# A change to a kernel

A Trainium2 kernel in raw Bass. Each change is traced through the code before it is run; then its result is given, and at the end why.

## The inputs

From the reference program:

~~~python
D_MODEL = 1024
BATCH = 1
SEQ = 256
DEPTH = 2
N_MIXERS = 3
N_ATTN_LAYERS = len(range(0, DEPTH, N_MIXERS))
N_CONV_LAYERS = len(range(1, DEPTH, N_MIXERS))
N_SGU_LAYERS = len(range(2, DEPTH, N_MIXERS))
ATTN_HEADS = 8
ATTN_HEAD_DIM = D_MODEL // (2 * ATTN_HEADS)
Q_BLOCK = 128
REL_BUCKETS = 32
REL_MAX_DIST = 128
CONV_WIDTH = 3
SGU_CHUNK = 128
SGU_GROUPS = 8
SGU_GROUP_DIM = D_MODEL // SGU_GROUPS
PEER_HEADS = 8
PEER_NKEYS = 128
PEER_EXPERTS = PEER_NKEYS * PEER_NKEYS
PEER_KEY_DIM = 256
PEER_HALF = PEER_KEY_DIM // 2
PEER_TOPK = 16
PEER_TOKEN_BLOCK = 128
EPS = 1e-6
kernel_name = "hybrid_diffattn_shortconv_gmlp_peer"
F32 = jnp.float32
_drawn_inputs = setup_inputs
def setup_inputs(seed: int = 0) -> dict:
    key = jax.random.key(seed)
    ks = iter(jax.random.split(key, 32))
    D = D_MODEL
    NA, NC, NS = N_ATTN_LAYERS, N_CONV_LAYERS, N_SGU_LAYERS
    DH = ATTN_HEAD_DIM
    def nrm(shape, scale):
        return jax.random.normal(next(ks), shape, F32) * scale
    return {
        "x": nrm((BATCH, SEQ, D), 1.0),
        "rel_bias": nrm((REL_BUCKETS, ATTN_HEADS), 0.5),
        "norm_mix": 1.0 + nrm((DEPTH, D), 0.02),
        "norm_ffn": 1.0 + nrm((DEPTH, D), 0.02),
        "attn_w_qkv": nrm((NA, D, 3 * D), D ** -0.5),
        "attn_q_gain": 1.0 + nrm((NA, DH), 0.02),
        "attn_k_gain": 1.0 + nrm((NA, DH), 0.02),
        "attn_lam_q1": nrm((NA, DH), 0.1),
        "attn_lam_k1": nrm((NA, DH), 0.1),
        "attn_lam_q2": nrm((NA, DH), 0.1),
        "attn_lam_k2": nrm((NA, DH), 0.1),
        "attn_sub_gain": 1.0 + nrm((NA, 2 * DH), 0.02),
        "attn_w_o": nrm((NA, D, D), D ** -0.5),
        "conv_w_in": nrm((NC, D, 3 * D), D ** -0.5),
        "conv_w": nrm((NC, CONV_WIDTH, D), CONV_WIDTH ** -0.5),
        "conv_w_out": nrm((NC, D, D), D ** -0.5),
        "sgu_w_in": nrm((NS, D, 2 * D), D ** -0.5),
        "sgu_v_gain": 1.0 + nrm((NS, D), 0.02),
        "sgu_w_s": nrm((NS, SGU_GROUPS, SGU_CHUNK, SGU_CHUNK), SGU_CHUNK ** -0.5),
        "sgu_b_s": 1.0 + nrm((NS, SGU_GROUPS, SGU_CHUNK), 0.02),
        "sgu_w_out": nrm((NS, D, D), D ** -0.5),
        "peer_w_q": nrm((DEPTH, D, PEER_HEADS * PEER_KEY_DIM), D ** -0.5),
        "peer_keys": nrm((DEPTH, PEER_HEADS, 2, PEER_NKEYS, PEER_HALF), PEER_HALF ** -0.5),
        "peer_u": nrm((DEPTH, PEER_EXPERTS, D), D ** -0.5),
        "peer_v": nrm((DEPTH, PEER_EXPERTS, D), 0.25),
    }
def setup_inputs(seed=0):
    import zlib
    import numpy as np
    out = dict(_drawn_inputs(seed))
    spreads = {}
    factors = {'attn_lam_q2': 2.799, 'attn_lam_k2': 5.201, 'attn_lam_k1': 2.87}
    for name, (base, spread) in spreads.items():
        noise = np.random.default_rng([zlib.crc32(name.encode()), seed]).standard_normal(out[name].shape)
        drawn = base * np.exp(spread * noise) if base else spread * noise
        out[name] = __import__('jax').numpy.asarray(drawn.astype(out[name].dtype))
    for name, factor in factors.items():
        out[name] = (out[name] * factor).astype(out[name].dtype)
    return out
~~~

## The kernel

This version passes the check below. Parts that the changes do not touch are left out, as marked.

~~~python
import math
from contextlib import ExitStack
import numpy as np
import concourse.bass as bass
from concourse import mybir
F32 = mybir.dt.float32
U32 = mybir.dt.uint32
I32 = mybir.dt.int32
ALU = mybir.AluOpType
ACT = mybir.ActivationFunctionType
AX = mybir.AxisListType
P = 128
D = 1024
SEQ = 256
DEPTH = 2
KT = D // P
HEADS = 8
DH = 64
BUCKETS = 32
MAX_DIST = 128
PH = 8
TOPK = 16
NKEYS = 128
EXPERTS = NKEYS * NKEYS
# ... lines 25 to 30 stand in the diff
EPS = 1e-6
LAM_INIT = 0.8 - 0.6 * math.exp(-0.3 * 0)
FAR = 383
GELU_C = math.sqrt(2.0 / math.pi)
LOW = -3.0e38
# ... lines 36 to 46 left out
def stage_uses(n):
    layer, block = divmod(n, 2)
    pp = [f"in{c}" for c in range(6)]
    tt = ["x0", "x1"]
# ... lines 51 to 79 stand in the diff
        self.number = {key: i for i, key in enumerate(order)}
    def bank(self, *key):
        return self.banks[self.number[key] % 2]
    def read_sem(self, *key):
        return self.read[self.number[key] % 2]
    def written_sem(self, *key):
        return self.written[self.number[key] % 2]
    def times(self, *key):
        return self.number[key] // 2
def build(nc, x, rel_bias, norm_mix, norm_ffn, w_qkv, q_gain, k_gain, lam_q1, lam_k1, lam_q2, lam_k2,
          sub_gain, w_o, conv_w_in, conv_w, conv_w_out, peer_w_q, peer_keys, peer_u, peer_v, one_hot, out):
    with ExitStack() as ctx:
        def sb(name, shape, dt=F32):
            return ctx.enter_context(nc.sbuf_tensor(name, shape, dt))
        def psum(name):
            return ctx.enter_context(nc.psum_tensor(name, [P, 512], F32))
        def sem(name):
            return ctx.enter_context(nc.semaphore(name))
        bias_dram = nc.dram_tensor("bias_by_distance", (HEADS, FAR + 1), F32, kind="Internal").ap()
        h = sb("h", [P, 2, D])
        xn = sb("xn", [P, D])
        xf = sb("xf", [P, 2, D])
        xT = sb("xT", [P, KT, P])
        yT = sb("yT", [P, KT, P])
        gain_mix = sb("gain_mix", [P, D])
        gain_ffn = sb("gain_ffn", [P, D])
        ident = sb("ident", [P, P])
        reverse = sb("reverse", [P, P])
        wring = sb("wring", [P, 2, KT * CHUNK])
        rows = sb("rows", [P, 3 * D])
        kT = sb("kT", [P, HEADS * SEQ + 16])
        vrows = sb("vrows", [P, 2, D])
        qTa = sb("qTa", [P, HEADS, P])
        bias = sb("bias", [P, HEADS, SEQ])
        ex = sb("ex", [P, 8, SEQ])
        attn = sb("attn", [P, 4, SEQ])
        aT = sb("aT", [P, 2, 4, P])
        scratch = sb("scratch", [P, 2 * D])
        qT = sb("qT", [P, 4, P])
        keysT = sb("keysT", [P, 2 * PH, NKEYS])
        score = sb("score", [P, 4, NKEYS])
        cand = sb("cand", [P, 2, TOPK, TOPK])
        pick = sb("pick", [P, 2, TOPK * TOPK])
        top = sb("top", [P, 2 * PH, TOPK])
# ... lines 124 to 131 stand in the diff
        row_f = sb("row_f", [P, 2, 2 * TOPK])
        idx_f = sb("idx_f", [P, 2 * TOPK])
        idx = sb("idx", [P, WINDOWS * SLOTS], U32)
        idx_now = sb("idx_now", [P, 2, 4 * GROUP], U32)
        gates = sb("gates", [P, WINDOWS * SLOTS])
# ... lines 137 to 139 left out
        root = sb("root", [P, 32])
        root_t = sb("root_t", [P, 32])
        mx = sb("mx", [P, 8])
        sums = sb("sums", [P, 8])
# ... lines 144 to 147 left out
        subg = sb("subg", [P, P])
# ... lines 149 to 170 left out
        pp, tt, ss = pools["pp"], pools["tt"], pools["ss"]
        loads = [(n, *what) for n in range(WINDOWS) for what in stage_loads(n)]
        load_no = {key: i for i, key in enumerate(loads)}
        x_in = [sem("x_in0"), sem("x_in1")]
        gains_in = [sem("gains_in0"), sem("gains_in1")]
# ... lines 176 to 178 left out
        w_in = [sem("w_in0"), sem("w_in1")]
        ident_made = sem("ident_made")
        consts_made = sem("consts_made")
        xn_ready = sem("xn_ready")
        qk_ready = sem("qk_ready")
        logit_max = sem("logit_max")
        exps = sem("exps")
        attn_ready = sem("attn_ready")
        y_ready = sem("y_ready")
        yT_ready = sem("yT_ready")
        z_ready = sem("z_ready")
        score_used = sem("score_used")
        idx_ready = sem("idx_ready")
        best_ready = sem("best_ready")
        best_exp = sem("best_exp")
# ... lines 194 to 215 left out
        zT = kT[:, 0:KT * (SEQ + 2)].rearrange("p (c t) -> p c t", c=KT)
        kTh = kT[:, 0:HEADS * SEQ].rearrange("p (h t) -> p h t", h=HEADS)
# ... lines 218 to 223 left out
        def copied(eng, pool, *keys):
            for key in keys:
                eng.wait_ge(pool.read_sem(*key), pool.times(*key) + 1)
        def written(eng, pool, *key):
            eng.wait_ge(pool.written_sem(*key), pool.times(*key) + 1)
        block = ctx.enter_context(nc.Block())
# ... lines 230 to 258 left out
        def _(pool):
# ... lines 260 to 278 left out
            def quarter_windows(pair, first):
                for q in range(2):
                    pool.wait_ge(idx_ready, 2 * pair + (q + 1))
                    if not first:
                        for r in range(RING):
                            pool.wait_ge(v_in[r], 16 * 16 * pair + 128 * (q - 2) + 128)
                    nc.gpsimd.tensor_copy(idx_now[:, q, :], idx[:, bass.ds(64 * pair + 32 * q, 32)]).then_inc(idx_copied, 1)
                    pool.wait_ge(idx_copied, 2 * pair + (q + 1))
# ... lines 287 to 296 left out
            for j in range(GROUP):
                last = WINDOWS * SLOTS - GROUP + j
                gather(v_dram, ring_v, v_used, v_in, last, False, 64 - GROUP + j)
        @block.tensor
        def _(pe):
            def take(pool, *key):
                if pool.times(*key):
                    pe.wait_ge(pool.read_sem(*key), pool.times(*key))
                return pool.bank(*key)
            def project(n, what, c, src):
                i = load_no[(n, what, c)]
                pe.wait_ge(w_in[i % 2], 16 * (i // 2 + 1))
                use = f"{what}{c}"
                bank = take(pp, n, use)
                for k in range(KT):
                    mm = nc.tensor.matmul(bank[:, :], src[:, k, :], wslot(i)[:, k, :], start=(k == 0), stop=(k == KT - 1))
                mm.then_inc(pp.written_sem(n, use), 1)
            def transpose4(n, use, tiles):
                bank = take(tt, n, use)
# ... lines 316 to 416 stand in the diff
                tt.written_sem("start", "convw"), 1)
# ... lines 418 to 438 stand in the diff
                    src = pool.bank(n, use)[:, :]
# ... lines 440 to 493 stand in the diff
                nc.scalar.activation(gelu_e[:, :], gelu_b[:, :], ACT.Exp, scale=-2.0 * GELU_C).then_inc(gelu_exp, 1)
                act.wait_ge(weight_ready, s + 1)
                for j in range(GROUP):
                    if not (isinstance(s, int) and s == 0):
                        act.wait_ge(v_used, s * GROUP + (j + 1 - GROUP))
                    nc.scalar.activation(diag[:, j, :], ident[:, :], ACT.Copy, scale=weight[:, j:j + 1]).then_inc(diag_ready, 1)
            act.dma_start(h[:, 1, :], x_dram[1]).then_inc(x_in[1], 16)
            act.dma_start(gain_ffn[:, :], norm_ffn[0:1, :].partition_broadcast(P)).then_inc(gains_in[0], 16)
# ... lines 502 to 509 left out
            for dst, src in small:
                act.dma_start(dst, src).then_inc(small_in, 16)
            act.wait_ge(lam_sum, 2)
            nc.scalar.activation(lam_s[:, :], lam_s[:, :], ACT.Exp).then_inc(lam_exp, 1)
            act.wait_ge(consts_made, 4)
            act.dma_start(bias_dram, bias_rows[:, :]).then_inc(bias_out, 16)
# ... lines 516 to 532 stand in the diff
            done = [0]
            def link(ins):
                done[0] += 1
                ins.then_inc(dve_step, 1)
                dve.wait_ge(dve_step, done[0])
            def rms(src3, count, dim):
                sq = scratch[:, 0:count * dim].rearrange("p (c d) -> p c d", d=dim)
                link(nc.vector.tensor_tensor(sq, src3, src3, ALU.mult))
                link(nc.vector.tensor_reduce(stat[:, 0:count], sq, AX.X, ALU.add))
                link(nc.vector.tensor_scalar(stat[:, 0:count], stat[:, 0:count], 1.0 / dim, EPS, ALU.mult, ALU.add))
                v, y, t = stat[:, 0:count], root[:, 0:count], root_t[:, 0:count]
                link(nc.vector.tensor_scalar(y.bitcast(U32), v.bitcast(U32), 1, None, ALU.logical_shift_right))
                link(nc.vector.tensor_scalar(y.bitcast(U32), y.bitcast(U32), -1.0, float(0x5F3759DF), ALU.mult, ALU.add))
                for _ in range(3):
                    link(nc.vector.tensor_tensor(t, y, y, ALU.mult))
                    link(nc.vector.tensor_tensor(t, t, v, ALU.mult))
                    link(nc.vector.tensor_scalar(t, t, -0.5, 1.5, ALU.mult, ALU.add))
                    link(nc.vector.tensor_tensor(y, y, t, ALU.mult))
            def norm(b, gain, dst):
# ... lines 552 to 554 left out
                dve.sem_inc(xn_ready, 1)
            def finish(window):
                b = window % 2
                dve.wait_ge(v_used, SLOTS * (window + 1))
                for half in range(2):
                    hh = h[:, b, half * 512:(half + 1) * 512]
                    link(nc.vector.tensor_tensor(hh, hh, acc[half][:, :], ALU.add))
# ... lines 562 to 591 stand in the diff
                a = scratch[:, 0:D].rearrange("p (c t) -> p c t", c=KT)
                t = scratch[:, D:2 * D].rearrange("p (c t) -> p c t", c=KT)
                for w in range(3):
                    tap = cw[:, w * KT:(w + 1) * KT].unsqueeze(2).to_broadcast([P, KT, P])
                    link(nc.vector.tensor_tensor(a if w == 0 else t, zT[:, :, b * P + w:b * P + w + P], tap, ALU.mult))
                    if w:
# ... lines 598 to 626 stand in the diff
                    link(nc.vector.tensor_tensor(cand[:, j, :, :], s0, s1, ALU.add))
                flat = [cand[:, j, :, :].rearrange("p a c -> p (a c)") for j in range(2)]
                top16(flat, [best[:, 2 * c + j, :] for j in range(2)], [pos[:, j * TOPK:(j + 1) * TOPK] for j in range(2)])
# ... lines 630 to 640 left out
                    link(nc.vector.tensor_reduce(row_f[:, side_no, :], one, AX.X, ALU.add))
                link(nc.vector.tensor_scalar(idx_f[:, :], row_f[:, 0, :], float(NKEYS), float(layer * EXPERTS), ALU.mult, ALU.add))
                link(nc.vector.tensor_tensor(idx_f[:, :], idx_f[:, :], row_f[:, 1, :], ALU.add))
# ... lines 644 to 696 stand in the diff
                        hh = h[:, b, c * CHUNK:(c + 1) * CHUNK]
# ... lines 698 to 714 stand in the diff
                dve.wait_ge(gelu_step, s * 5 + 1)
                nc.vector.scalar_tensor_tensor(out=gelu_b[:, :], in0=gelu_a[:, :], scalar=1.0, in1=dots[:, :],
                                               op0=ALU.add, op1=ALU.mult).then_inc(gelu_arg, 1)
                nc.vector.tensor_tensor(dots_g[:, :], dots[:, :], gates[:, bass.ds(s * GROUP, GROUP)], ALU.mult).then_inc(gelu_step, 1)
                dve.wait_ge(gelu_exp, s + 1)
                nc.vector.tensor_scalar(gelu_e[:, :], gelu_e[:, :], 1.0, None, ALU.add).then_inc(gelu_step, 1)
# ... lines 721 to 723 left out
                if not fresh:
                    dve.wait_ge(diag_ready, s * GROUP)
                nc.vector.tensor_tensor(weight[:, :], gelu_e[:, :], dots_g[:, :], ALU.mult).then_inc(gelu_step, 1)
                dve.wait_ge(gelu_step, s * 5 + 5)
                dve.sem_inc(weight_ready, 1)
# ... lines 729 to 732 left out
            dve.sem_inc(consts_made, 1)
            link(nc.vector.tensor_scalar(qg[:, 0:1], qg[:, 0:1], DH ** -0.5, None, ALU.mult))
            dve.sem_inc(consts_made, 1)
            link(nc.vector.tensor_scalar(subg[:, :], subg[:, :], 1.0 - LAM_INIT, None, ALU.mult))
            for i in range(2):
                pair = lam4[:, 2 * i, :]
                link(nc.vector.tensor_tensor(pair, pair, lam4[:, 2 * i + 1, :], ALU.mult))
                link(nc.vector.tensor_reduce(lam_s[:, i:i + 1], pair, AX.X, ALU.add))
                dve.sem_inc(lam_sum, 1)
# ... lines 742 to 746 left out
            dve.sem_inc(tt.read_sem("start", "convw"), 1)
            written(dve, tt, "start", "bias")
# ... lines 749 to 765 stand in the diff
        'peer_keys', 'peer_u', 'peer_v']
def kernel(**inputs):
# ... lines 768 to 780 left out
~~~

## The check

Each version is built for the chip and then run in the instruction-level simulator with its race detector on. The run must end, and the outputs must be finite and agree with the reference within bounds. A version can fail by a data race, a semaphore race, a deadlock, NaN or inf, wrong values, a read of memory that it has not written, or a refusal by the build. The simulator fills memory that was never written with NaN and refuses most reads of bytes that still belong to an earlier tile. The race detector takes semaphore waits and drains, with what follows from them, as order. Queue order serves between TensorE's matmuls and transposes, except in the row-tile case below; on another engine it does not order a compute instruction's write after an earlier compute instruction's read, whatever the distance. It also counts as data races, when nothing orders them, two engines on one PSUM bank and 32-partition quadrant, reads included; two matmuls from different row tiles of one tiling mode into one bank and quadrant; and two Pool instructions in which different Q7 cores both read or both write the same 16 partitions, the cores being counted from each operand's start partition. A wait on an engine's compute instruction covers its earlier compute instructions. Most reads of SBUF or PSUM bytes last written under another tensor's name are refused, padding included.

## Change 1, to the kernel above

~~~diff
--- before.py
+++ after.py
@@ -25,6 +25,8 @@
 SLOTS = PH * TOPK
 GROUP = 8
 GROUPS = SLOTS // GROUP
+TICKS = 2 * GROUPS
+LATE = 6
 RING = 4
 WINDOWS = DEPTH * (SEQ // P)
 CHUNK = 512
@@ -51,29 +53,24 @@
     ss = []
     if n == 0:
         tt += [f"spread{c}" for c in range(4)]
+    tt += ["q0", "q1", "k0", "k1"] if layer == 0 else ["z0", "z1", "g0", "g1"]
+    if block == 0:
+        tt += [f"keys{c}" for c in range(4)]
     if layer == 0:
-        tt += ["q0", "q1", "k0", "k1"]
         for c in range(2):
             ss += [f"logits{pair}{m}" for pair in (2 * c, 2 * c + 1) for m in range(2)]
             tt += [f"attn{c}{kb}" for kb in range(block + 1)]
             pp += [f"pv{c}"]
         tt += ["y0", "y1"]
-    else:
-        tt += ["z0", "z1", "g0", "g1"]
     pp += ["out0", "out1"]
     tt += ["f0", "f1"]
-    if block == 0:
-        tt += [f"keys{c}" for c in range(4)]
-    for c in range(4):
-        pp += [f"wq{c}"]
-        tt += [f"qt{c}"]
-        ss += [f"score{c}"]
+    pp += [f"wq{c}" for c in range(4)]
+    tt += [f"qt{c}" for c in range(4)]
+    ss += [f"score{c}" for c in range(4)]
     return pp, tt, ss
 def stage_loads(n):
-    loads = [("in", c) for c in range(6)] + [("out", c) for c in range(2)]
-    if n % 2 == 0:
-        loads += [("keys", 0)]
-    return loads + [("wq", c) for c in range(4)]
+    keys = [("keys", 0)] if n % 2 == 0 else []
+    return [("in", c) for c in range(6)] + keys + [(what, c) for what, cs in (("out", 2), ("wq", 4)) for c in range(cs)]
 class Pool:
     def __init__(self, banks, written, read, order):
         self.banks, self.written, self.read = banks, written, read
@@ -124,8 +121,8 @@
         top_i = sb("top_i", [P, 2 * PH, TOPK], U32)
         top_f = sb("top_f", [P, 2 * PH, TOPK])
         best = sb("best", [P, PH, TOPK])
-        best_e = sb("best_e", [P, PH, TOPK])
-        best_s = sb("best_s", [P, PH])
+        best_e = sb("best_e", [P, 2, TOPK])
+        best_s = sb("best_s", [P, 2])
         pos = sb("pos", [P, 2 * TOPK], U32)
         pos2 = sb("pos2", [P, 2, 2 * TOPK], U32)
         pos_f = sb("pos_f", [P, 2, 2 * TOPK])
@@ -316,101 +313,117 @@
                 for j, tile in enumerate(tiles):
                     t = nc.tensor.transpose(bank[:, j * P:(j + 1) * P], tile, ident[:, :])
                 t.then_inc(tt.written_sem(n, use), 1)
-            def side(n, g):
+            def tiles(src, first):
+                return [src[:, (first + j) * P:(first + j + 1) * P] for j in range(4)]
+            def logits(n, pair):
+                nk = (n + 1) * P
+                for m in range(2):
+                    use = f"logits{pair}{m}"
+                    bank = take(ss, n, use)
+                    for i in range(2):
+                        mm = nc.tensor.matmul(bank[:, i * SEQ:i * SEQ + nk], qTa[m * DH:(m + 1) * DH, 2 * pair + i, :],
+                                              kTh[m * DH:(m + 1) * DH, 2 * pair + i, 0:nk], start=True, stop=True)
+                    mm.then_inc(ss.written_sem(n, use), 1)
+            def turn_attention(n, c):
+                pe.wait_ge(attn_ready, 2 * n + c + 1)
+                for kb in range(n + 1):
+                    transpose4(n, f"attn{c}{kb}", [attn[:, i, kb * P:(kb + 1) * P] for i in range(4)])
+            def mix_values(n, c):
+                copied(pe, tt, *((n, f"attn{c}{kb}") for kb in range(n + 1)))
+                copied(pe, pp, *((m, f"in{k}") for m in range(n + 1) for k in (4, 5)))
+                bank = take(pp, n, f"pv{c}")
+                for i in range(4):
+                    head = 4 * c + i
+                    for kb in range(n + 1):
+                        mm = nc.tensor.matmul(bank[:, i * P:(i + 1) * P], aT[:, kb, i, :],
+                                              vrows[:, kb, head * P:(head + 1) * P], start=(kb == 0), stop=(kb == n))
+                mm.then_inc(pp.written_sem(n, f"pv{c}"), 1)
+            def side(n, q):
                 layer, b = divmod(n, 2)
-                if g == 1:
+                if q == 2:
                     pe.wait_ge(xn_ready, 2 * n + 1)
                     for c in range(2):
-                        transpose4(n, f"x{c}", [xn[:, (4 * c + j) * P:(4 * c + j + 1) * P] for j in range(4)])
-                if g == 3 and n == 0:
+                        transpose4(n, f"x{c}", tiles(xn, 4 * c))
+                if 2 <= q <= 7:
+                    if q == 2:
+                        copied(pe, tt, (n, "x0"), (n, "x1"))
+                    project(n, "in", q - 2, xT)
+                if q == 5 and n == 0:
                     pe.wait_ge(bias_in, 16)
                     pe.wait_ge(ident_made, 2)
                     for c in range(4):
                         bank = take(tt, n, f"spread{c}")
                         nc.tensor.matmul(bank[:, :], reverse[:, :], ex[:, 2 * c:2 * c + 2, :].rearrange("p h k -> p (h k)"),
                                          start=True, stop=True).then_inc(tt.written_sem(n, f"spread{c}"), 1)
-                chunks = {1: [0], 2: [1, 2], 3: [3, 4], 4: [5]}
-                for c in chunks.get(g, []):
-                    copied(pe, tt, (n, "x0"), (n, "x1"))
-                    project(n, "in", c, xT)
-                if g == 4 and layer == 0:
+                if q == 8 and layer == 0:
                     pe.wait_ge(qk_ready, n + 1)
-                    for part, at in (("q", 0), ("k", D)):
+                    for part, first in (("q", 0), ("k", KT)):
                         for c in range(2):
-                            transpose4(n, f"{part}{c}", [rows[:, at + (4 * c + j) * P:at + (4 * c + j + 1) * P] for j in range(4)])
-                if g == 4 and layer == 1:
+                            transpose4(n, f"{part}{c}", tiles(rows, first + 4 * c))
+                if q == 9 and layer == 1:
                     pe.wait_ge(z_ready, b + 1)
-                    for part, at in (("z", D), ("g", 0)):
+                    for part, first in (("z", KT), ("g", 0)):
                         for c in range(2):
-                            transpose4(n, f"{part}{c}", [rows[:, at + (4 * c + j) * P:at + (4 * c + j + 1) * P] for j in range(4)])
-                if g in (5, 6) and layer == 0:
-                    c = g - 5
-                    nk = (b + 1) * P
-                    copied(pe, tt, *((n, f"{part}{k}") for part in "qk" for k in range(2)))
-                    for pair in (2 * c, 2 * c + 1):
-                        for m in range(2):
-                            use = f"logits{pair}{m}"
-                            bank = take(ss, n, use)
-                            for i in range(2):
-                                mm = nc.tensor.matmul(bank[:, i * SEQ:i * SEQ + nk], qTa[m * DH:(m + 1) * DH, 2 * pair + i, :],
-                                                      kTh[m * DH:(m + 1) * DH, 2 * pair + i, 0:nk], start=True, stop=True)
-                            mm.then_inc(ss.written_sem(n, use), 1)
-                    pe.wait_ge(attn_ready, 2 * n + c + 1)
-                    for kb in range(b + 1):
-                        transpose4(n, f"attn{c}{kb}", [attn[:, i, kb * P:(kb + 1) * P] for i in range(4)])
-                    copied(pe, tt, *((n, f"attn{c}{kb}") for kb in range(b + 1)))
-                    copied(pe, pp, (n, "in4"), (n, "in5"))
-                    bank = take(pp, n, f"pv{c}")
-                    for i in range(4):
-                        head = 4 * c + i
-                        for kb in range(b + 1):
-                            mm = nc.tensor.matmul(bank[:, i * P:(i + 1) * P], aT[:, kb, i, :],
-                                                  vrows[:, kb, head * P:(head + 1) * P], start=(kb == 0), stop=(kb == b))
-                    mm.then_inc(pp.written_sem(n, f"pv{c}"), 1)
-                if g == 7:
+                            transpose4(n, f"{part}{c}", tiles(rows, first + 4 * c))
+                if layer == 0:
+                    if q in (9, 10, 12, 13):
+                        if q == 9:
+                            copied(pe, tt, *((n, f"{part}{k}") for part in "qk" for k in range(2)))
+                        logits(n, {9: 0, 10: 1, 12: 2, 13: 3}[q])
+                    if q in (13, 16):
+                        turn_attention(n, (q - 13) // 3)
+                    if q in (14, 17):
+                        mix_values(n, (q - 14) // 3)
+                if q == 19 and layer == 0:
+                    pe.wait_ge(y_ready, n + 1)
+                    for c in range(2):
+                        transpose4(n, f"y{c}", tiles(rows, 4 * c))
+                out_at = 19 if layer == 0 else 12
+                if q == out_at:
                     if layer == 0:
-                        pe.wait_ge(y_ready, n + 1)
-                        for c in range(2):
-                            transpose4(n, f"y{c}", [rows[:, (4 * c + j) * P:(4 * c + j + 1) * P] for j in range(4)])
                         copied(pe, tt, (n, "y0"), (n, "y1"))
                     else:
                         pe.wait_ge(yT_ready, b + 1)
-                    for c in range(2):
-                        project(n, "out", c, yT)
-                if g == 9:
+                    project(n, "out", 0, yT)
+                if q == out_at + 1:
+                    project(n, "out", 1, yT)
+                if q == 11 - layer and b == 0:
+                    i = load_no[(n, "keys", 0)]
+                    pe.wait_ge(w_in[i % 2], 16 * (i // 2 + 1))
+                    for c in range(4):
+                        transpose4(n, f"keys{c}", tiles(wring[:, i % 2, :], 4 * c))
+                if q == 22:
                     pe.wait_ge(xn_ready, 2 * n + 2)
                     for c in range(2):
-                        transpose4(n, f"f{c}", [xf[:, b, (4 * c + j) * P:(4 * c + j + 1) * P] for j in range(4)])
-                    if b == 0:
-                        i = load_no[(n, "keys", 0)]
-                        pe.wait_ge(w_in[i % 2], 16 * (i // 2 + 1))
-                        for c in range(4):
-                            transpose4(n, f"keys{c}", [wring[:, i % 2, (4 * c + j) * P:(4 * c + j + 1) * P] for j in range(4)])
-                if 9 <= g <= 12:
-                    c = g - 9
+                        transpose4(n, f"f{c}", tiles(xf[:, b, :], 4 * c))
                     copied(pe, tt, (n, "f0"), (n, "f1"))
-                    project(n, "wq", c, xT)
+                    project(n, "wq", 0, xT)
+                turn_at = {23: 0, 24: 1, 26: 2, 28: 3}
+                if q in turn_at:
+                    c = turn_at[q]
                     copied(pe, pp, (n, f"wq{c}"))
-                    transpose4(n, f"qt{c}", [rows[:, (4 * c + j) * P:(4 * c + j + 1) * P] for j in range(4)])
+                    transpose4(n, f"qt{c}", tiles(rows, 4 * c))
+                    if c < 3:
+                        project(n, "wq", c + 1, xT)
                     copied(pe, tt, (n, f"qt{c}"), (2 * layer, f"keys{c}"))
                     bank = take(ss, n, f"score{c}")
                     for j in range(4):
                         mm = nc.tensor.matmul(bank[:, j * P:(j + 1) * P], qT[:, j, :], keysT[:, 4 * c + j, :], start=True, stop=True)
                     mm.then_inc(ss.written_sem(n, f"score{c}"), 1)
-            def add_experts(group, first, last):
-                for j in range(GROUP):
+            def add_experts(group, slots, first, last):
+                for j in slots:
                     pe.wait_ge(v_in[j % RING], group * 32 + 16 * (j // RING + 1))
                     pe.wait_ge(diag_ready, group * GROUP + (j + 1))
                     for half in range(2):
                         mm = nc.tensor.matmul(acc[half][:, :], diag[:, j, :], ring_v[:, j % RING, half * 512:(half + 1) * 512],
                                               start=(first and j == 0), stop=(last and j == GROUP - 1))
                     mm.then_inc(v_used, 1)
-            def step(s):
+            def step(s, half):
                 if s > 0:
                     g = s - 1
-                    if g % GROUPS == 0 and g:
+                    if g % GROUPS == 0 and g and half == 0:
                         pe.wait_ge(acc_read, g // GROUPS)
-                    add_experts(g, g % GROUPS == 0, g % GROUPS == GROUPS - 1)
+                    add_experts(g, HALVES[half], g % GROUPS == 0, g % GROUPS == GROUPS - 1)
             pe.wait_ge(ident_made, 1)
             pe.wait_ge(small_in, SMALL * 16)
             nc.tensor.transpose(tt.bank("start", "convw")[:, 0:24], cw_rows[:, :], ident[0:24, 0:24]).then_inc(
@@ -418,21 +431,18 @@
             pe.wait_ge(dve_step, 1)
             nc.tensor.matmul(tt.bank("start", "bias")[0:HEADS, 0:FAR + 1], rel[:, :], hot[:, :], start=True, stop=True).then_inc(
                 tt.written_sem("start", "bias"), 1)
-            for g in range(GROUPS):
-                side(0, g)
-            for n in range(WINDOWS - 1):
-                for g in range(GROUPS):
-                    step(n * GROUPS + g)
-                    side(n + 1, g)
-            last = (WINDOWS - 1) * GROUPS
-            step(last)
-            step(last + 1)
-            with nc.tensor.Fori(last + 1, last + GROUPS - 1) as group:
-                add_experts(group, False, False)
-            step(last + GROUPS)
+            for q in range(TICKS - LATE):
+                side(0, q)
+            for tick in range((WINDOWS - 1) * TICKS + LATE):
+                step(tick // 2, tick % 2)
+                side(*divmod(tick + TICKS - LATE, TICKS))
+            alone = ((WINDOWS - 1) * TICKS + LATE) // 2
+            with nc.tensor.Fori(alone - 1, WINDOWS * GROUPS - 1) as group:
+                add_experts(group, range(GROUP), False, False)
+            add_experts(WINDOWS * GROUPS - 1, range(GROUP), False, True)
         @block.scalar
         def _(act):
-            def side(n, g):
+            def side(n, q):
                 layer, b = divmod(n, 2)
                 def copy(pool, use, dst, scale=1.0):
                     written(act, pool, n, use)
@@ -440,54 +450,63 @@
                     if len(dst.shape) == 3:
                         src = src.rearrange("p (a c) -> p a c", a=4)
                     nc.scalar.activation(dst, src, ACT.Copy, scale=scale).then_inc(pool.read_sem(n, use), 1)
-                if g == 1:
+                if q == 2:
                     for c in range(2):
                         copy(tt, f"x{c}", xT[:, 4 * c:4 * c + 4, :])
-                chunks = {1: [0], 2: [1, 2], 3: [3, 4], 4: [5]}
-                for c in chunks.get(g, []):
+                if 2 <= q <= 7:
+                    c = q - 2
                     if layer == 0 and c >= 4:
                         copy(pp, f"in{c}", vrows[:, b, (c - 4) * CHUNK:(c - 3) * CHUNK])
                     else:
                         copy(pp, f"in{c}", rows[:, c * CHUNK:(c + 1) * CHUNK])
-                if g == 4 and layer == 0:
+                if q == 8 and layer == 0:
                     act.wait_ge(consts_made, 3)
                     for c in range(2):
                         copy(tt, f"q{c}", qTa[:, 4 * c:4 * c + 4, :], qg[:, 0:1])
                     for c in range(2):
                         copy(tt, f"k{c}", kTh[:, 4 * c:4 * c + 4, b * P:(b + 1) * P], qg[:, 1:2])
-                if g == 4 and layer == 1:
+                if q == 9 and layer == 1:
                     for c in range(2):
                         copy(tt, f"z{c}", zT[:, 4 * c:4 * c + 4, 2 + b * P:2 + (b + 1) * P])
                     for c in range(2):
                         copy(tt, f"g{c}", qTa[:, 4 * c:4 * c + 4, :])
-                if g in (5, 6) and layer == 0:
-                    c = g - 5
-                    nk = (b + 1) * P
-                    act.wait_ge(logit_max, 2 * n + c + 1)
-                    for i in range(8):
-                        nc.scalar.activation(ex[:, i, 0:nk], ex[:, i, 0:nk], ACT.Exp, bias=mx[:, i:i + 1],
-                                             accum_out=sums[:, i:i + 1]).then_inc(exps, 1)
-                    for kb in range(b + 1):
-                        copy(tt, f"attn{c}{kb}", aT[:, kb, :, :])
-                    copy(pp, f"pv{c}", rows[:, c * CHUNK:(c + 1) * CHUNK])
-                if g == 7 and layer == 0:
-                    for c in range(2):
-                        copy(tt, f"y{c}", yT[:, 4 * c:4 * c + 4, :])
-                if g == 9:
+                if layer == 0:
+                    if q in (11, 14):
+                        c = (q - 11) // 3
+                        nk = (b + 1) * P
+                        act.wait_ge(logit_max, 2 * n + c + 1)
+                        for i in range(8):
+                            nc.scalar.activation(ex[:, i, 0:nk], ex[:, i, 0:nk], ACT.Exp, bias=mx[:, i:i + 1],
+                                                 accum_out=sums[:, i:i + 1]).then_inc(exps, 1)
+                    if q in (13, 16):
+                        c = (q - 13) // 3
+                        for kb in range(b + 1):
+                            copy(tt, f"attn{c}{kb}", aT[:, kb, :, :])
+                    if q in (14, 17):
+                        c = (q - 14) // 3
+                        copy(pp, f"pv{c}", rows[:, c * CHUNK:(c + 1) * CHUNK])
+                    if q == 19:
+                        for c in range(2):
+                            copy(tt, f"y{c}", yT[:, 4 * c:4 * c + 4, :])
+                if q == 11 - layer and b == 0:
+                    for c in range(4):
+                        copy(tt, f"keys{c}", keysT[:, 4 * c:4 * c + 4, :])
+                if q == 22:
                     for c in range(2):
                         copy(tt, f"f{c}", xT[:, 4 * c:4 * c + 4, :])
-                    if b == 0:
-                        for c in range(4):
-                            copy(tt, f"keys{c}", keysT[:, 4 * c:4 * c + 4, :])
-                if 9 <= g <= 12:
-                    c = g - 9
-                    copy(pp, f"wq{c}", rows[:, c * CHUNK:(c + 1) * CHUNK])
+                    copy(pp, "wq0", rows[:, 0:CHUNK])
+                turn_at = {23: 0, 24: 1, 26: 2, 28: 3}
+                if q in turn_at:
+                    c = turn_at[q]
                     copy(tt, f"qt{c}", qT[:, :, :])
+                    if c < 3:
+                        copy(pp, f"wq{c + 1}", rows[:, (c + 1) * CHUNK:(c + 2) * CHUNK])
                     if 4 * n + c:
                         act.wait_ge(score_used, 4 * n + c)
                     copy(ss, f"score{c}", score[:, :, :])
-                if g == 13:
-                    act.wait_ge(best_ready, n + 1)
+                if q in (25, 27, 29, 31):
+                    c = (q - 25) // 2
+                    act.wait_ge(best_ready, 4 * n + c + 1)
                     nc.scalar.activation(best_e[:, :, :], best_e[:, :, :], ACT.Exp).then_inc(best_exp, 1)
             def step(s):
                 act.wait_ge(gelu_arg, s + 1)
@@ -516,17 +535,19 @@
             act.wait_ge(bias_out, 16)
             spread = bass.AP(tensor=bias_dram.tensor, offset=0, ap=[[1, P], [FAR + 1, HEADS], [1, SEQ]])
             act.dma_start(ex[:, :, :], spread).then_inc(bias_in, 16)
-            for g in range(GROUPS):
-                side(0, g)
-            for n in range(WINDOWS - 1):
-                for g in range(GROUPS):
-                    step(n * GROUPS + g)
-                    side(n + 1, g)
-                    if n == 1 and g == 0:
-                        act.wait_ge(xn_ready, 4)
-                        act.dma_start(gain_mix[:, :], norm_mix[1:2, :].partition_broadcast(P)).then_inc(gains_in[1], 16)
-                        act.dma_start(gain_ffn[:, :], norm_ffn[1:2, :].partition_broadcast(P)).then_inc(gains_in[1], 16)
-            with nc.scalar.Fori((WINDOWS - 1) * GROUPS, WINDOWS * GROUPS) as s:
+            for q in range(TICKS - LATE):
+                side(0, q)
+            for tick in range((WINDOWS - 1) * TICKS + LATE):
+                if tick % 2:
+                    step(tick // 2)
+                n, q = divmod(tick + TICKS - LATE, TICKS)
+                side(n, q)
+                if n == 2 and q == 0:
+                    act.wait_ge(xn_ready, 4)
+                    act.dma_start(gain_mix[:, :], norm_mix[1:2, :].partition_broadcast(P)).then_inc(gains_in[1], 16)
+                    act.dma_start(gain_ffn[:, :], norm_ffn[1:2, :].partition_broadcast(P)).then_inc(gains_in[1], 16)
+            alone = ((WINDOWS - 1) * TICKS + LATE) // 2
+            with nc.scalar.Fori(alone, WINDOWS * GROUPS) as s:
                 step(s)
         @block.vector
         def _(dve):
@@ -562,30 +583,34 @@
                 dve.sem_inc(acc_read, 1)
                 if window >= WINDOWS - 2:
                     dve.sem_inc(h_done, 1)
-            def attention(n, c):
-                b = n
-                nk = (b + 1) * P
+            def add_bias(n, pair):
+                nk = (n + 1) * P
                 first_key = SEQ - nk
-                for k in range(4):
-                    pair, m = 2 * c + k // 2, k % 2
+                for m in range(2):
                     key = (n, f"logits{pair}{m}")
                     written(dve, ss, *key)
                     src = ss.bank(*key)[:, :].rearrange("p (i k) -> p i k", i=2)[:, :, 0:nk]
-                    at = 4 * (k // 2) + m
+                    at = 4 * (pair % 2) + m
                     link(nc.vector.tensor_tensor(ex[:, at:at + 3:2, 0:nk], src,
                                                  bias[:, 2 * pair:2 * pair + 2, first_key:first_key + nk], ALU.add))
                     dve.sem_inc(ss.read_sem(*key), 1)
-                link(nc.vector.tensor_reduce(mx[:, :], ex[:, :, 0:nk], AX.X, ALU.max))
+            def negative_max(n):
+                link(nc.vector.tensor_reduce(mx[:, :], ex[:, :, 0:(n + 1) * P], AX.X, ALU.max))
                 link(nc.vector.tensor_scalar(mx[:, :], mx[:, :], -1.0, None, ALU.mult))
                 dve.sem_inc(logit_max, 1)
+            def difference(n, c):
+                nk = (n + 1) * P
                 dve.wait_ge(exps, 8 * (2 * n + c + 1))
                 link(nc.vector.reciprocal(sums[:, :], sums[:, :]))
                 second = sums[:, :].rearrange("p (i m) -> p i m", m=2)[:, :, 1]
                 link(nc.vector.tensor_scalar(second, second, neg_lam[:, 0:1], None, ALU.mult))
                 for i in range(4):
-                    link(nc.vector.tensor_scalar(ex[:, 2 * i + 1, 0:nk], ex[:, 2 * i + 1, 0:nk], sums[:, 2 * i + 1:2 * i + 2], None, ALU.mult))
-                    link(nc.vector.scalar_tensor_tensor(out=attn[:, i, 0:nk], in0=ex[:, 2 * i, 0:nk], scalar=sums[:, 2 * i:2 * i + 1],
-                                                        in1=ex[:, 2 * i + 1, 0:nk], op0=ALU.mult, op1=ALU.add))
+                    last = nc.vector.tensor_scalar(ex[:, 2 * i + 1, 0:nk], ex[:, 2 * i + 1, 0:nk], sums[:, 2 * i + 1:2 * i + 2], None, ALU.mult)
+                link(last)
+                for i in range(4):
+                    last = nc.vector.scalar_tensor_tensor(out=attn[:, i, 0:nk], in0=ex[:, 2 * i, 0:nk], scalar=sums[:, 2 * i:2 * i + 1],
+                                                          in1=ex[:, 2 * i + 1, 0:nk], op0=ALU.mult, op1=ALU.add)
+                link(last)
                 dve.sem_inc(attn_ready, 1)
             def convolve(b):
                 copied(dve, tt, *((2 + b, f"{part}{k}") for part in "zg" for k in range(2)))
@@ -598,29 +623,30 @@
                         link(nc.vector.tensor_tensor(a, a, t, ALU.add))
                 link(nc.vector.tensor_tensor(yT[:, :, :], a, qTa[:, :, :], ALU.mult))
                 dve.sem_inc(yT_ready, 1)
-            def route(n, c):
-                layer = n // 2
+            def top16(values, tops, indices):
+                for v, t in zip(values, tops):
+                    last = nc.vector.max(t[:, 0:8], v)
+                link(last)
+                for v, t, i in zip(values, tops, indices):
+                    last = nc.vector.max_index(i[:, 0:8], t[:, 0:8], v)
+                link(last)
+                for v, t in zip(values, tops):
+                    last = nc.vector.match_replace(v, t[:, 0:8], v, LOW)
+                link(last)
+                for v, t in zip(values, tops):
+                    last = nc.vector.max(t[:, 8:16], v)
+                link(last)
+                for v, t, i in zip(values, tops, indices):
+                    last = nc.vector.max_index(i[:, 8:16], t[:, 8:16], v)
+                link(last)
+            def best_keys(n, c):
                 copied(dve, ss, (n, f"score{c}"))
                 hp = range(4 * c, 4 * c + 4)
-                def top16(values, tops, indices):
-                    for v, t in zip(values, tops):
-                        last = nc.vector.max(t[:, 0:8], v)
-                    link(last)
-                    for v, t, i in zip(values, tops, indices):
-                        last = nc.vector.max_index(i[:, 0:8], t[:, 0:8], v)
-                    link(last)
-                    for v, t in zip(values, tops):
-                        last = nc.vector.match_replace(v, t[:, 0:8], v, LOW)
-                    link(last)
-                    for v, t in zip(values, tops):
-                        last = nc.vector.max(t[:, 8:16], v)
-                    link(last)
-                    for v, t, i in zip(values, tops, indices):
-                        last = nc.vector.max_index(i[:, 8:16], t[:, 8:16], v)
-                    link(last)
                 top16([score[:, j, :] for j in range(4)], [top[:, k, :] for k in hp], [top_i[:, k, :] for k in hp])
                 dve.sem_inc(score_used, 1)
                 link(nc.vector.tensor_copy(top_f[:, 4 * c:4 * c + 4, :], top_i[:, 4 * c:4 * c + 4, :]))
+            def best_pairs(n, c):
+                layer = n // 2
                 for j in range(2):
                     s0 = top[:, 4 * c + 2 * j, :].unsqueeze(2).to_broadcast([P, TOPK, TOPK])
                     s1 = top[:, 4 * c + 2 * j + 1, :].unsqueeze(1).to_broadcast([P, TOPK, TOPK])
@@ -644,53 +670,59 @@
                 at = n * SLOTS + c * 2 * TOPK
                 link(nc.vector.tensor_copy(idx[:, at:at + 2 * TOPK], idx_f[:, :]))
                 dve.sem_inc(idx_ready, 1)
-            def gate(n):
-                link(nc.vector.tensor_tensor(best_e[:, :, :], best[:, :, :], best[:, :, 0:1].to_broadcast([P, PH, TOPK]), ALU.subtract))
+            def gate(n, c):
+                pair = best[:, 2 * c:2 * c + 2, :]
+                link(nc.vector.tensor_tensor(best_e[:, :, :], pair, pair[:, :, 0:1].to_broadcast([P, 2, TOPK]), ALU.subtract))
                 dve.sem_inc(best_ready, 1)
-                dve.wait_ge(best_exp, n + 1)
+                dve.wait_ge(best_exp, 4 * n + c + 1)
                 link(nc.vector.tensor_reduce(best_s[:, :], best_e[:, :, :], AX.X, ALU.add))
                 link(nc.vector.reciprocal(best_s[:, :], best_s[:, :]))
-                g3 = gates[:, n * SLOTS:(n + 1) * SLOTS].rearrange("p (h k) -> p h k", h=PH)
-                link(nc.vector.tensor_tensor(g3, best_e[:, :, :], best_s[:, :].unsqueeze(2).to_broadcast([P, PH, TOPK]), ALU.mult))
-            def side(n, g):
+                at = n * SLOTS + c * 2 * TOPK
+                g3 = gates[:, at:at + 2 * TOPK].rearrange("p (h k) -> p h k", h=2)
+                link(nc.vector.tensor_tensor(g3, best_e[:, :, :], best_s[:, :].unsqueeze(2).to_broadcast([P, 2, TOPK]), ALU.mult))
+            def side(n, q):
                 layer, b = divmod(n, 2)
-                if g == 0:
-                    if layer:
-                        finish(n - 2)
+                if q == 1:
                     if layer == 0:
                         dve.wait_ge(x_in[b], 16)
                     dve.wait_ge(gains_in[layer], 32)
                     norm(b, gain_mix, xn[:, :])
-                if n == 0 and g == 3:
-                    for k in range(4):
-                        key = (n, f"spread{k}")
+                if q == 5 and n == 0:
+                    for c in range(4):
+                        key = (n, f"spread{c}")
                         written(dve, tt, *key)
-                        link(nc.vector.tensor_copy(bias[:, 2 * k:2 * k + 2, :].rearrange("p h k -> p (h k)"), tt.bank(*key)[:, :]))
+                        link(nc.vector.tensor_copy(bias[:, 2 * c:2 * c + 2, :].rearrange("p h k -> p (h k)"), tt.bank(*key)[:, :]))
                         dve.sem_inc(tt.read_sem(*key), 1)
-                if g == 4 and layer == 0:
-                    copied(dve, pp, *((n, f"in{c}") for c in range(4)))
-                    qk = rows[:, 0:2 * D].rearrange("p (c d) -> p c d", d=DH)
-                    rms(qk, 32, DH)
-                    link(nc.vector.tensor_tensor(qk, qk, root[:, 0:32].unsqueeze(2).to_broadcast([P, 32, DH]), ALU.mult))
-                    dve.sem_inc(qk_ready, 1)
-                if g == 4 and layer == 1:
-                    if b == 0:
-                        link(nc.vector.memset(zT[:, :, 0:2], 0.0))
-                    copied(dve, pp, *((n, f"in{c}") for c in range(2, 6)))
-                    link(nc.vector.tensor_tensor(rows[:, D:2 * D], rows[:, D:2 * D], rows[:, 2 * D:3 * D], ALU.mult))
-                    dve.sem_inc(z_ready, 1)
-                if g in (5, 6) and layer == 0:
-                    attention(n, g - 5)
-                if g == 5 and layer == 1:
-                    convolve(b)
-                if g == 7 and layer == 0:
-                    copied(dve, pp, (n, "pv0"), (n, "pv1"))
-                    o3 = rows[:, 0:D].rearrange("p (h d) -> p h d", h=HEADS)
-                    rms(o3, HEADS, P)
-                    link(nc.vector.tensor_tensor(o3, o3, root[:, 0:HEADS].unsqueeze(2).to_broadcast([P, HEADS, P]), ALU.mult))
-                    link(nc.vector.tensor_tensor(o3, o3, subg[:, :].unsqueeze(1).to_broadcast([P, HEADS, P]), ALU.mult))
-                    dve.sem_inc(y_ready, 1)
-                if g == 8:
+                if layer == 0:
+                    if q == 6:
+                        copied(dve, pp, *((n, f"in{c}") for c in range(4)))
+                        qk = rows[:, 0:2 * D].rearrange("p (c d) -> p c d", d=DH)
+                        rms(qk, 32, DH)
+                        link(nc.vector.tensor_tensor(qk, qk, root[:, 0:32].unsqueeze(2).to_broadcast([P, 32, DH]), ALU.mult))
+                        dve.sem_inc(qk_ready, 1)
+                    if q in (10, 11, 13, 14):
+                        add_bias(n, {10: 0, 11: 1, 13: 2, 14: 3}[q])
+                    if q in (11, 14):
+                        negative_max(n)
+                    if q in (12, 15):
+                        difference(n, (q - 12) // 3)
+                    if q == 18:
+                        copied(dve, pp, (n, "pv0"), (n, "pv1"))
+                        o3 = rows[:, 0:D].rearrange("p (h d) -> p h d", h=HEADS)
+                        rms(o3, HEADS, P)
+                        link(nc.vector.tensor_tensor(o3, o3, root[:, 0:HEADS].unsqueeze(2).to_broadcast([P, HEADS, P]), ALU.mult))
+                        link(nc.vector.tensor_tensor(o3, o3, subg[:, :].unsqueeze(1).to_broadcast([P, HEADS, P]), ALU.mult))
+                        dve.sem_inc(y_ready, 1)
+                else:
+                    if q == 8:
+                        if b == 0:
+                            link(nc.vector.memset(zT[:, :, 0:2], 0.0))
+                        copied(dve, pp, *((n, f"in{c}") for c in range(2, 6)))
+                        link(nc.vector.tensor_tensor(rows[:, D:2 * D], rows[:, D:2 * D], rows[:, 2 * D:3 * D], ALU.mult))
+                        dve.sem_inc(z_ready, 1)
+                    if q == 10:
+                        convolve(b)
+                if q == (21 if layer == 0 else 14):
                     for c in range(2):
                         key = (n, f"out{c}")
                         written(dve, pp, *key)
@@ -698,17 +730,21 @@
                         link(nc.vector.tensor_tensor(hh, hh, pp.bank(*key)[:, :], ALU.add))
                         dve.sem_inc(pp.read_sem(*key), 1)
                     norm(b, gain_ffn, xf[:, b, :])
-                if 9 <= g <= 12:
-                    route(n, g - 9)
-                if g == 13:
-                    gate(n)
-            def step(s, b):
-                fresh = isinstance(s, int) and s == 0
-                for j in range(GROUP):
+                if 24 <= q <= 31:
+                    c = (q - 24) // 2
+                    if q % 2 == 0:
+                        best_keys(n, c)
+                    else:
+                        best_pairs(n, c)
+                        gate(n, c)
+            def dot(s, b, slots):
+                for j in slots:
                     dve.wait_ge(u_in[j % RING], s * 32 + 16 * (j // RING + 1))
                     row = ring_u[:, j % RING, :]
                     nc.vector.tensor_tensor_reduce(row, row, xf[:, b, :], 1.0, 0.0, ALU.mult, ALU.add,
                                                    dots[:, j:j + 1]).then_inc(dot_done, 1)
+            def weigh(s):
+                fresh = isinstance(s, int) and s == 0
                 dve.wait_ge(dot_done, s * GROUP + GROUP)
                 nc.vector.scalar_tensor_tensor(out=gelu_a[:, :], in0=dots[:, :], scalar=0.044715, in1=dots[:, :],
                                                op0=ALU.mult, op1=ALU.mult).then_inc(gelu_step, 1)
@@ -749,17 +785,22 @@
             link(nc.vector.tensor_copy(bias_rows[:, :], tt.bank("start", "bias")[0:HEADS, 0:FAR + 1]))
             dve.sem_inc(tt.read_sem("start", "bias"), 1)
             dve.sem_inc(consts_made, 1)
-            for g in range(GROUPS):
-                side(0, g)
-            for n in range(WINDOWS - 1):
-                for g in range(GROUPS):
-                    step(n * GROUPS + g, n % 2)
-                    side(n + 1, g)
-            step((WINDOWS - 1) * GROUPS, 1)
-            finish(WINDOWS - 2)
-            with nc.vector.Fori((WINDOWS - 1) * GROUPS + 1, WINDOWS * GROUPS) as s:
-                step(s, 1)
+            for q in range(TICKS - LATE):
+                side(0, q)
+            for tick in range((WINDOWS - 1) * TICKS + LATE):
+                s, half = divmod(tick, 2)
+                dot(s, (s // GROUPS) % 2, HALVES[half])
+                if half:
+                    weigh(s)
+                if tick % TICKS == 1 and s:
+                    finish(s // GROUPS - 1)
+                side(*divmod(tick + TICKS - LATE, TICKS))
+            alone = ((WINDOWS - 1) * TICKS + LATE) // 2
+            with nc.vector.Fori(alone, WINDOWS * GROUPS) as s:
+                dot(s, 1, range(GROUP))
+                weigh(s)
             finish(WINDOWS - 1)
+HALVES = (range(0, GROUP // 2), range(GROUP // 2, GROUP))
 SMALL = 12
 _INS = ['x', 'rel_bias', 'norm_mix', 'norm_ffn', 'attn_w_qkv', 'attn_q_gain', 'attn_k_gain', 'attn_lam_q1', 'attn_lam_k1',
         'attn_lam_q2', 'attn_lam_k2', 'attn_sub_gain', 'attn_w_o', 'conv_w_in', 'conv_w', 'conv_w_out', 'peer_w_q',
~~~

### Trace

1. Hunks in order.
- Constants: `TICKS = 32`, `LATE = 6`.
- `stage_uses` and `stage_loads`: `keys` moves ahead of attention and out.
- `best_e`, `best_s` shrink to one chunk of two heads.
- PE: sides run per tick q, `add_experts` takes slots, new step halves and final Fori.
- ACT: same ticks; gate exp four times per window.
- DVE: attention split into `add_bias`, `negative_max`, `difference`; route split into `best_keys`, `best_pairs`; `gate` per chunk; `dot` and `weigh` split; `finish` moved.
- `HALVES` at module level, read only when build is called.

2. Do the PE's uses follow the pool order? Layer 0 tt: x at q=2, spread 5, q/k 8, keys 11, attn0 13, attn1 16, y 19, f 22, qt 23/24/26/28. The list gives the same. Layer 1: x, z/g at 9, keys 10, f, qt. pp: in 2..7, pv 14 and 17, out 19/20 (12/13 in layer 1), wq0 22, wq1..3 at 23, 24, 26. ss: logits at 9, 10, 12, 13, then scores. All agree, so bank parity and counts hold.

3. Weights: loads are in0..5, keys, out, wq, and the PE consumes them in that order (keys at 11 or 10, before out at 19 or 12). The loader's waits are left out; its load list is the shared `loads`.

4. Loop bounds. Ticks run 0..101; `divmod(tick + 26, 32)` ends at (3, 31). `alone` = 51. DVE and ACT do s=0..50, then Fori 51..63. PE ticks 100 and 101 are step 50, group 49; Fori covers groups 50..62, then 63 with stop. Every group is taken once. For s=48..50, `(s // GROUPS) % 2` is 1, as in the Fori.

5. Experts of window 0 now begin at tick 0, beside side(0, 26). Is idx there? `best_pairs(0, 0)` ran at q=25, giving `idx_ready` 1; chunk 1 arrives at q=27, tick 1, after both dots of group 0. If Pool copied both quarters before any gather, dot(0) would hang. The gather lines are left out, but the printed wait settles their place. At pair 1, q=1 it asks `v_in >= 256 + 128*(1-2) + 128` = 256, all of quarter 1's v rows, while the tail after the loop shows v gathers trailing by GROUP. Quarter 1's last v rows are therefore issued among quarter 2's gathers. With both copies up front that wait could never be met in the version that passes, so gathers lie inside the q loop. Quarter 0 then needs only `idx_ready` 1.

6. Later chunks: quarter 1 serves group 4, tick 8, with idx at tick 1. Chunk 3 is ready at q=31, tick 5. Window 1's first chunk is ready at side(1, 25), tick 31; dot(16) is at tick 32. Group 15's v rows, issued beside group 16's u rows, also have their index. Gates: group 0 is read at tick 1, chunk 0 was written at q=25. Columns `at = n*128 + c*32` match those of `idx`.

7. Can the rings and the sides form a cycle? dot half 1 at tick 2s+1 needs u rows behind v rows of group s-1, whose slots 4..7 need PE half 0 at tick 2s, thus PE sides through 2s-1. ACT step(s) at tick 2s+1 waits `v_used` for all of group s-1, PE half 1 at the same tick, after PE side 2s only. PE's matmuls need diag from ACT tick 2s-1. weigh(s) needs ACT's step at its own tick, so an ACT side of the preceding tick must not depend on a later DVE side.

8. Test that against each side.
- PE: q=2 needs DVE 1; 8 needs 6; 9 needs 8; logits 10 needs DVE 10; 12 needs 11; 13 needs 13 and attn from 12; 16 needs 15; 19 needs 18; layer 1's 12 needs 10; 22 needs 21 or 14.
- ACT: 11 and 14 need `logit_max` of the same q; 24, 26, 28 need `score_used` from DVE of that q; odd 25..31 need `best_ready` of that q.
- DVE: 12 and 15 need exps from 11 and 14; 18 needs pv1 from 17; 24, 26, 28, 30 need scores from 23, 24, 26, 28.
None reaches forward. At q=11, ACT's exps precede the keys copies; DVE 11 needs only PE 10, so PE's wait for the second pair of keys banks ends.

9. `finish`: tick 33 waits `v_used` 128, from PE ticks 32 and 33, whose diag came at tick 31. The dots and weigh of tick 33 are already issued, so Pool can proceed. PE's group 16 starts at tick 34 behind `acc_read` 1; `half == 0` carries the wait and `first and j == 0` the start. Likewise 65/66 and 97/98. Does norm of window 2 see the sum? side(2, 1) is tick 39, after 33; side(3, 1) is tick 71, after 65.

10. Reuse in attention. `difference(n, 1)` overwrites `attn` while PE transposed it for c=0 at q=13. DVE waits `exps` 8*(2n+2); those exps follow ACT's q=13 copies, each behind `written` of those transposes. Ordered. `ex` slots 0..3 are rewritten at q=13 after the linked difference; `mx` and `sums` are reused behind the waited exps. In `difference`, four scalings touch disjoint slices; the link on the last covers the others before the combine reads them.

11. Other buffers.
- `aT`: rewritten by ACT at q=16 after PE transposes issued behind the q=14 matmuls.
- `keysT`: window 2's copies wait on PE transposes that come after window 1's scores.
- `rows`: wq copies wait on projections issued after the older transposes.
- `qT` and `score`: the first behind PE's previous score, the second behind `score_used` 4n+c.
- `yT`: convolve for window 3 comes after DVE saw out1 written in window 2.
- `xf`: window 2 writes slot 0 at tick 52, after window 0's dots (0..31); window 3 writes slot 1 at tick 84, after 63.
- `gain_mix` and `gain_ffn`: reloaded after `xn_ready` 4.

12. `best_e` per chunk: gate writes it, increments `best_ready` 4n+c+1, waits `best_exp` 4n+c+1, then reduces; the next gate follows a linked read. Shapes [P,2,16] and the [P,2] broadcast agree. `dots` in half 0 is rewritten only after weigh's `gelu_step` s*5+5 wait, which covers its readers. Lines 630 to 640, now in `best_pairs`, are unseen; nothing printed shows them using `hp`, which stayed in `best_keys`.

13. Weighing: no fault is found. The riskiest new access is the first gather, with only chunk 0 routed; `pool.wait_ge(idx_ready, 2 * pair + (q + 1))`, asked per quarter, closes it. What is left is the unseen loader and Pool body. Forecast: the version should pass.

Verdict before the run: it passes the check (chance of passing: 85 in 100).

### Result

The version passed the check.

## Why change 1 passed

A near version deadlocked:

~~~text
DeadlockException: Deadlock detected!
simulate(): machine quiescent with 54 timeline(s) still parked — deadlock:
  core 0 I-1628: parked on SemWait { wait: SyncWait { sync_type: semaphore, id: 106, ant_name: Some("tt_read0"), wait_mode: sem_ge_imm, wait_value: Some(8), wait_reg: None }, receive_overhead_ns: 29 }
  core 0 I-1648: parked on Device
~~~

From that version to this one:

~~~diff
--- before.py
+++ after.py
@@ -54,6 +54,8 @@
     if n == 0:
         tt += [f"spread{c}" for c in range(4)]
+    tt += ["q0", "q1", "k0", "k1"] if layer == 0 else ["z0", "z1", "g0", "g1"]
+    if block == 0:
+        tt += [f"keys{c}" for c in range(4)]
     if layer == 0:
-        tt += ["q0", "q1", "k0", "k1"]
         for c in range(2):
             ss += [f"logits{pair}{m}" for pair in (2 * c, 2 * c + 1) for m in range(2)]
@@ -61,9 +63,5 @@
             pp += [f"pv{c}"]
         tt += ["y0", "y1"]
-    else:
-        tt += ["z0", "z1", "g0", "g1"]
     pp += ["out0", "out1"]
-    if block == 0:
-        tt += [f"keys{c}" for c in range(4)]
     tt += ["f0", "f1"]
     pp += [f"wq{c}" for c in range(4)]
~~~

One place where this change can break is the numbering of the `tt` pool. `Pool` numbers uses in list order, and `take` waits for `pool.times(*key)` reads of that bank, so the list must follow the PE's own issue order. The change moves the key transposes to `if q == 11 - layer and b == 0:`, which in layer 0 is ahead of the `attn` and `y` transposes. The lines that keep this right are `tt += ["q0", "q1", "k0", "k1"] if layer == 0 else ...` followed at once by the `keys` uses.

With the two start uses numbered first (their place is left out, but the message's value fits), `k1` is 11 and `keys0` is 12. The wait is for 6 reads of bank 0, and uses 0, 2, 4, 6, 8 and 10 supply them.

The near version listed `keys` after `attn00`, `attn10`, `y0` and `y1`, which makes `keys0` use 16. `tt_read0` then had to reach 8, the value in the message. The two missing reads, of `attn00` and `y0`, follow transposes that the PE issues only at q=13 and q=19, behind that wait. I-1628 is therefore likely the PE's wait for `keys0`; the message names no engine. The rule comes from the code.

The trace in hindsight. The forecast was right. Step 2 decided it: it listed the PE's order, "keys 11, attn0 13", against the pool list, the very comparison that the near version fails, though without computing the wait value. Step 8 added that the wait for the later keys banks ends.



Step 5 infers the place of the gathers from a printed wait; steps 3 and 12 leave the loader's waits and lines 630 to 640 open. The pass settles these for the simulator. It says nothing further about the chip.

To carry over. When a change moves work in an engine's issue order and banks are handed out by position in a list, recount each moved use's number, bank and read count, and check that every read it waits for comes from work issued earlier.
